# A change to a kernel

A Trainium2 kernel in raw Bass. Each change is traced through the code before it is run; then its result is given, and at the end why.

## The inputs

From the reference program:

~~~python
D_MODEL = 1024
BATCH = 1
SEQ = 256
DEPTH = 2
GRID_W = 64
RMS_EPS = 1e-6
LB_FLOOR = 1e-12
MASK_VALUE = -1e30
A_DK = 128
A_DV = A_DK
A_WIDTH = D_MODEL // 2
A_HEADS = A_WIDTH // A_DK
HGRN_CHUNK = 32
B_DH = 64
B_WIDTH = D_MODEL - A_WIDTH
B_HEADS = B_WIDTH // B_DH
NA_KR = 8
NA_KC = 16
C_CONFIGS = ((128, 1), (512, 4), (2048, 16))
C_GROUPS = len(C_CONFIGS)
C_DH = 64
C_WIDTH = D_MODEL // 2
C_HPG = C_WIDTH // C_DH
ATTN_BLOCK = 128
POOL_WINDOWS = (2, 4, 8, 16)
POOL_CH = D_MODEL - C_WIDTH
POOL_GC = POOL_CH // len(POOL_WINDOWS)
D_FF = ((8 * D_MODEL // 3 + 255) // 256) * 256
FFN_CONV = 3
EVEN_IN = 5 * A_WIDTH + 3 * B_WIDTH
ODD_IN = 3 * C_GROUPS * C_WIDTH + POOL_CH
MIX_W = D_MODEL
N_EVEN = (DEPTH + 1) // 2
N_ODD = DEPTH // 2
kernel_name = 'hybrid_hgrn2_natten_dilated_pool_encoder'
F32 = jnp.float32
_drawn_inputs = setup_inputs
def setup_inputs(seed: int = 0) -> dict:
    key = jax.random.key(seed)
    ks = jax.random.split(key, 20)
    nrm = lambda k, shape, s=1.0: s * jax.random.normal(k, shape, F32)
    return {
        'x': nrm(ks[0], (BATCH, SEQ, D_MODEL)),
        'c': nrm(ks[1], (BATCH, D_MODEL)),
        'ada_w': nrm(ks[2], (DEPTH, D_MODEL, 6 * D_MODEL), 0.5 * D_MODEL ** -0.5),
        'ada_b': nrm(ks[3], (DEPTH, 6 * D_MODEL), 0.02),
        'norm_mix_g': 1.0 + nrm(ks[4], (DEPTH, D_MODEL), 0.1),
        'norm_ffn_g': 1.0 + nrm(ks[5], (DEPTH, D_MODEL), 0.1),
        'even_w_in': nrm(ks[6], (N_EVEN, D_MODEL, EVEN_IN), D_MODEL ** -0.5),
        'even_w_out': nrm(ks[7], (N_EVEN, MIX_W, D_MODEL), MIX_W ** -0.5),
        'hgrn_lb_logits': nrm(ks[8], (N_EVEN, A_WIDTH)),
        'hgrn_norm_g': 1.0 + nrm(ks[9], (N_EVEN, A_DV), 0.1),
        'na_rpb': nrm(ks[10], (N_EVEN, B_HEADS, 2 * NA_KR - 1, 2 * NA_KC - 1), 0.1),
        'odd_w_in': nrm(ks[11], (N_ODD, D_MODEL, ODD_IN), D_MODEL ** -0.5),
        'odd_w_out': nrm(ks[12], (N_ODD, MIX_W, D_MODEL), MIX_W ** -0.5),
        'pool_w': nrm(ks[13], (N_ODD, len(POOL_WINDOWS), POOL_GC, POOL_GC), POOL_GC ** -0.5),
        'pool_scale': 1.0 + nrm(ks[14], (N_ODD, POOL_CH), 0.1),
        'ffn_w_up': nrm(ks[15], (DEPTH, D_MODEL, 2 * D_FF), D_MODEL ** -0.5),
        'ffn_conv_w': nrm(ks[16], (DEPTH, FFN_CONV, D_FF), FFN_CONV ** -0.5),
        'ffn_conv_b': nrm(ks[17], (DEPTH, D_FF), 0.02),
        'ffn_w_down': nrm(ks[18], (DEPTH, D_FF, D_MODEL), D_FF ** -0.5),
        'final_norm_g': 1.0 + nrm(ks[19], (D_MODEL,), 0.1),
    }
def setup_inputs(seed=0):
    import zlib
    import numpy as np
    out = dict(_drawn_inputs(seed))
    spreads = {}
    factors = {'hgrn_norm_g': 3.635, 'na_rpb': 8.0, 'pool_scale': 3.041, 'ffn_conv_b': 8.0}
    for name, (base, spread) in spreads.items():
        noise = np.random.default_rng([zlib.crc32(name.encode()), seed]).standard_normal(out[name].shape)
        drawn = base * np.exp(spread * noise) if base else spread * noise
        out[name] = __import__('jax').numpy.asarray(drawn.astype(out[name].dtype))
    for name, factor in factors.items():
        out[name] = (out[name] * factor).astype(out[name].dtype)
    return out
~~~

## The kernel

This version passes the check below. Parts that the changes do not touch are left out, as marked.

~~~python
from contextlib import ExitStack
from functools import partial
import numpy as np
import concourse.bass as bass
from concourse import mybir
ALU = mybir.AluOpType
ACT = mybir.ActivationFunctionType
AX_X = mybir.AxisListType.X
F32 = mybir.dt.float32
F32R = mybir.dt.float32r
I32 = mybir.dt.int32
P = 128
D = 1024
T = 256
KT = D // P
# ... lines 16 to 19 left out
D_FF = 2816
FT = D_FF // P
GRID_W, NA_KR, NA_KC = 64, 8, 16
NA_HEADS, DH = 8, 64
# ... lines 24 to 27 left out
SCALE = DH ** -0.5
UNIT = 2048
RAW = 4
# ... lines 31 to 36 stand in the diff
HALVED = 4
EVEN = (10, 11, 12, 13, 14, 15, 2, 3, 4, 5, 0, 1, 6, 7, 8, 9)
# ... lines 39 to 42 left out
    return tuple(s for s in (2 * (p - NA_AT), 2 * (p - NA_AT) + 1) if 0 <= s < NA_STEPS)
ODD = (0, 2, 4, 6, 8, 10, 12, 14, 16, 18, 19, 1, 3, 5, 7, 9, 11, 13, 15, 17)
FIRST_HEADS, POOL_UNITS, LAST_SCORES = 9, 11, 17
# ... lines 46 to 51 left out
SB = 64
# ... lines 53 to 55 left out
RES = 4
STRIPS = 4
ROW = T + 2 * T // RES
C_ID, C_MEAN, C_EPS = 0, 128, 256
# ... lines 60 to 67 left out
V_C, V_ADAB = 0, 8
V_NMIX, V_NFFN, V_FIN, V_PSC, V_LB, V_HG, V_CB = 104, 120, 136, 144, 148, 152, 153
V_CW = 197
V_ALL = V_CW + 2 * 3 * FT
NORM_AT = (0, 11, 19, 30)
# ... lines 73 to 83 left out
    half, b = p // 64, p % 64
# ... lines 85 to 96 left out
    first = np.clip(c - NA_KC // 2, 0, GRID_W - NA_KC)
# ... lines 98 to 109 left out
def encoder(nc, x, c, ada_w, ada_b, norm_mix_g, norm_ffn_g, even_w_in, even_w_out, hgrn_lb_logits, hgrn_norm_g,
            na_rpb, odd_w_in, odd_w_out, pool_w, pool_scale, ffn_w_up, ffn_conv_w, ffn_conv_b, ffn_w_down,
            final_norm_g, consts_in, out):
    with ExitStack() as ctx:
        place = [(nc.sbuf_base + 63) // 64 * 64]
        def at(name, shape, dt, offset):
            return nc.alloc_sbuf_tensor_at(name, shape, dt, offset=offset)
# ... lines 117 to 123 left out
        def sem(name):
            return ctx.enter_context(nc.semaphore(name))
        w_raw = sb("w_raw", [P, RAW, UNIT])
        at_w = place[0]
        w_hi = sb("w_hi", [P, SPLIT, UNIT], F32R)
        w_lo = sb("w_lo", [P, SPLIT, UNIT], F32R)
        ada_raw = sb("ada_raw", [P, 2, 1024])
        mod_acc = sb("mod_acc", [P, 4096])
        xT = sb("xT", [P, KT, T])
# ... lines 133 to 136 left out
        mods = sb("mods", [P, 2, 48])
        gain = sb("gain", [P, 4, KT])
        rstd = sb("rstd", [P, T])
# ... lines 140 to 145 left out
        pstat = sb("pstat", [P, 4, 3, 2])
# ... lines 147 to 151 left out
        arena = place[0]
        assert arena + 69 * 1024 <= nc.sbuf_usable_end, (arena, nc.sbuf_usable_end)
        K = 1024
        squared = [at(f"squared{n}", [P, KT, T], F32, arena + first * K) for n, first in enumerate((60, 60, 60, 60))]
# ... lines 156 to 176 left out
        conv = at("conv", [P, 2, T], F32, arena + 44 * K)
        gated = at("gated", [P, 2, T], F32, arena + 46 * K)
        hid = at("hid", [P, 2, T], F32, arena + 48 * K)
        zo = at("zo", [P, N_OI, 512], F32, arena)
# ... lines 181 to 191 left out
        late_raw = at("late_raw", [P, 2, 1024], F32, arena + 52 * K)
        pool_hi = at("pool_hi", [P, KT // 2, T], F32R, arena + 56 * K)
# ... lines 194 to 199 stand in the diff
        big = ctx.enter_context(nc.psum_tensor("big", [P, 4, 512], F32))
        aux = ctx.enter_context(nc.psum_tensor("aux", [P, 2, 512], F32))
        halved_bank = [acc[:, 0], acc[:, 1], big[:, 0], big[:, 1]]
# ... lines 203 to 223 left out
        w_landed = [sem(f"w_landed{i}") for i in range(RAW)]
        s_hi, s_lo, w_used = sem("s_hi"), sem("s_lo"), sem("w_used")
# ... lines 226 to 233 left out
        gain_ready, norm_sq, norm_sum, rstd_ready, norm_mul, h_hi_ready, h_lo_ready = (
            sem("gain_ready"), sem("norm_sq"), sem("norm_sum"), sem("rstd_ready"), sem("norm_mul"), sem("h_hi_ready"),
# ... lines 236 to 241 stand in the diff
            sem("hid_lo_ready"))
# ... lines 243 to 259 left out
        def stream(eng, first, count, unroll, step):
            trips = count // unroll
            if trips > 1:
                with eng.Fori(0, trips) as i:
                    for j in range(unroll):
                        step(i, first + j)
            elif trips == 1:
                for j in range(unroll):
                    step(0, first + j)
            for j in range(trips * unroll, count):
                step(0, first + j)
# ... lines 271 to 281 left out
        def _(sp):
# ... lines 283 to 303 left out
            load_halves(2)
# ... lines 305 to 311 stand in the diff
                    dst = w_raw[:, slot, :].rearrange("p (k n) -> p k n", k=k)
                    for part in (slice(0, k // 2), slice(k // 2, k)):
                        sp.dma_start(dst[:, part, :], src[:, part, :]).then_inc(w_landed[slot], 16)
                else:
                    dst = w_raw[:, slot, :].rearrange("p (k h n) -> p k h n", k=KT, h=2)
                    for h in (0, 1):
                        sp.dma_start(dst[:, :, h, :], src[:, :, h, :]).then_inc(w_landed[slot], 16)
            def columns(w):
                return w.rearrange("(k p) n -> p k n", p=P)
            def project(w, first, count, skip=0):
                stream(sp, first + skip, count - skip, 4,
# ... lines 323 to 330 stand in the diff
                                                             .rearrange("u p k n -> p (u k) n")))
            def rest_tile(tile):
                sp.wait_ge(ada_used, ADA1 + tile - 1)
                k, q, slot = tile % KT, tile // KT, tile % 2
                sp.dma_start(ada_raw[:, slot, :], ada_w[0, k * P:(k + 1) * P, 2048 + q * 1024:3072 + q * 1024]).then_inc(
# ... lines 336 to 460 left out
        def _(act):
            def split_hi(i, n, parts=(0, 1)):
# ... lines 463 to 480 stand in the diff
                    rms_ready, 1)
            def norm(idx, shift):
                for k in range(KT):
                    act.wait_ge(norm_mul, (idx - 1) * KT + k + 1)
                    nc.scalar.activation(h_hi[:, k, :], work[:, k, :], ACT.Identity,
                                         bias=shift[:, k:k + 1]).then_inc(h_hi_ready, 1)
# ... lines 487 to 631 left out
            for b in (0, 1):
                act.wait_ge(gla_mean, b + 1)
                nc.scalar.activation(head_col[:, b, :], aux[:, b, 0:4], ACT.Sqrt,
                                     bias=consts[:, C_EPS:C_EPS + 1]).then_inc(gla_rms, 1)
            for b in (0, 1):
# ... lines 637 to 682 stand in the diff
                    act.wait_ge(turned, STEPS + r + 1)
                    if r >= 2:
                        act.wait_ge(attended, STEPS + r - 1)
                    nc.scalar.activation(cpt[:, r % 2, :], aux[:, r % 2, 0:ROW], ACT.Copy).then_inc(probs_kept, 1)
# ... lines 687 to 700 left out
            def heads_hi(half):
                act.wait_ge(out_placed, STEPS // 2 + 4 * (half + 1))
                nc.scalar.activation(h_hi[:, 2 * half:2 * half + 2, :], work[:, 2 * half:2 * half + 2, :],
                                     ACT.Copy).then_inc(h_hi_ready, 1)
# ... lines 705 to 711 stand in the diff
                        lane = slice(64 * side, 64 * side + 64)
                        for t in range(TT):
                            residue = (2 * t + side + (0 if u < 16 else 1)) % RES
                            ins = nc.scalar.activation(zo[lane, 14 + residue, u % 2 * 256:(u % 2 + 1) * 256],
                                                       acc[lane, p % 2, t * T:(t + 1) * T], ACT.Copy)
                    ins.then_inc(z_evicted, 1)
# ... lines 718 to 724 stand in the diff
                    dilated(s)
                if p == LAST_SCORES:
                    act.wait_ge(pool_mixed, 1)
                    for g in range(4):
                        nc.scalar.activation(work[:, 4 + g, :], big[:, g // 2, (g % 2) * T:(g % 2 + 1) * T], ACT.Copy,
                                             scale=vecs[:, V_PSC + g:V_PSC + g + 1]).then_inc(pool_taken, 1)
# ... lines 731 to 780 left out
        def _(dve):
# ... lines 782 to 786 left out
            def split_lo(i, n, parts=(0, 1), each=1):
                if isinstance(i, int) and n >= UNITS:
# ... lines 789 to 797 stand in the diff
                    before += ADA2 - ADA1 - ADA1_POOL
                dve.wait_ge(landed[slot], (i2 + t2 + 1 - before // 2) * 16)
                sums = mod_acc[:, q * 1024:(q + 1) * 1024]
                if fresh:
                    dve.tensor_scalar(sums, ada_raw[:, slot, :], cact[:, 0:1], None, ALU.mult).then_inc(ada_used, 1)
# ... lines 803 to 808 left out
            def take_mods(e, l, first, count, bank):
# ... lines 810 to 813 left out
                dve.tensor_tensor(by_strip(mods[:].rearrange("p l n -> p (l n)")[:, at:at + count]),
                                  bank[:, P:2 * P].rearrange("p (j r) -> p r j", j=STRIPS)[:, 0:count // STRIPS, :],
                                  by_strip(vecs[:, cols]), ALU.add).then_inc(mod_ready, 1)
                dve.wait_ge(mod_ready, e + 1)
            def make_gain(idx, l, first, v):
                dve.scalar_tensor_tensor(out=gain[:, idx, :], in0=mods[:, l, first:first + KT], scalar=1.0,
                                         in1=vecs[:, v:v + KT], op0=ALU.add, op1=ALU.mult).then_inc(gain_ready, 1)
# ... lines 821 to 831 stand in the diff
                    if step < KT:
                        dve.scalar_tensor_tensor(out=order(work[:, step, :])[0], in0=order(xT[:, step, :])[1],
                                                 scalar=gain[:, idx, step:step + 1], in1=order(by_token)[1], op0=ALU.mult,
                                                 op1=ALU.mult).then_inc(norm_mul, 1)
                    if step < LAG:
                        continue
                    k = step - LAG
                    dve.wait_ge(h_hi_ready, NORM_AT[idx] + k + 1)
                    dve.scalar_tensor_tensor(out=h_lo[:, k, :], in0=work[:, k, :], scalar=shift[:, k:k + 1],
                                             in1=h_hi[:, k, :].bitcast(F32), op0=ALU.add,
                                             op1=ALU.subtract).then_inc(h_lo_ready, 1)
# ... lines 843 to 1036 left out
            mixed_lo(MIX_AT[0] + 2, slice(0, 2))
            head_scaled(1)
# ... lines 1039 to 1044 stand in the diff
                        k = 2 * (n - first - 1)
                        dve.wait_ge(norm_sq, KT * 2 * l + k + 2)
# ... lines 1047 to 1049 left out
                    for g in (0, 1):
# ... lines 1051 to 1053 left out
                        else:
                            dve.wait_ge(w_used, n + 1)
                        dve.scalar_tensor_tensor(out=xT[:, k, :], in0=acc[:, bank, g * T:(g + 1) * T],
# ... lines 1057 to 1063 stand in the diff
                if j < 24:
# ... lines 1065 to 1072 left out
                else:
# ... lines 1074 to 1081 stand in the diff
                    def step(i, n):
                        u = n - first_up
# ... lines 1084 to 1099 stand in the diff
                        dve.tensor_tensor(hid_lo[:, bass.ds(i * 4 + u, 1), :].rearrange("p u n -> p (u n)"),
                                          hid[:, a, :],
                                          hid_hi[:, bass.ds(i * 4 + u, 1), :].rearrange("p u n -> p (u n)").bitcast(F32),
# ... lines 1103 to 1109 stand in the diff
                    for u in range(N_UP):
# ... lines 1111 to 1119 left out
                if l == 0:
# ... lines 1121 to 1126 stand in the diff
                for k in range(KT):
                    if k < KT - 1:
                        dve.wait_ge(down_summed, 4 * l + k // 2 + 1)
                    else:
                        dve.wait_ge(w_used, first_down + N_DN)
                    summed = acc[:, 0, 0:T] if k == KT - 1 else big[:, k // 2, (k % 2) * T:(k % 2 + 1) * T]
# ... lines 1133 to 1145 stand in the diff
                    dve.wait_ge(turned, STEPS + s - 3)
# ... lines 1147 to 1158 left out
            for p in range(N_OI):
                for s in BESIDE.get(p, ()):
                    dilated(s)
                if p == LAST_SCORES + 1:
# ... lines 1163 to 1169 stand in the diff
                    j += 1
# ... lines 1171 to 1205 left out
        def _(pe):
            def three(dst, w, h, start, stop, swap=False):
                for n, (a, b) in enumerate(((w[0], h[0]), (w[0], h[1]), (w[1], h[0]))):
                    lhsT, rhs = (b, a) if swap else (a, b)
                    ins = pe.matmul(dst, lhsT, rhs, start=start and n == 0, stop=stop and n == 2, skip_group_check=True)
# ... lines 1211 to 1217 stand in the diff
                return h_hi[:, k, :], h_lo[:, k, :]
            def feature_major(n, a, h_from=None, order=range(KT), per=1, beside=()):
                steps = [(k, g) for k in order for g in (0, 1)] if h_from is not None else \
                    [(k, g) for g in (0, 1) for k in range(KT)]
                for count, (k, g) in enumerate(steps):
# ... lines 1223 to 1229 stand in the diff
                        beside[BREAKS[len(beside)].index(count + 1)]()
                ins.then_inc(w_used, 1)
            def token_major(n, a, order=None, beside=()):
                for t in range(TT):
# ... lines 1234 to 1240 stand in the diff
                            beside[BREAKS[len(beside)].index(count)]()
                ins.then_inc(w_used, 1)
            def staggered(k, t):
                return (h_hi[:, k, 64:192], h_lo[:, k, 64:192]) if t == 0 else (wrap_hi[:, k, :], wrap_lo[:, k, :])
            def units(first, start, count, form, freed, freed_base, fresh=2, h_from=None):
                def step(i, n):
                    split_ready(i, 2, n)
                    if not isinstance(i, int) or n - first >= fresh:
                        pe.wait_ge(freed, i * (2 * freed_per) + (freed_base + (n - first) * freed_per - freed_per))
                    form(n, (n - first) % 2, **({"h_from": h_from} if h_from is not None and n == start else {}))
                freed_per = 2 if freed is x_updated else 1
                head = min(count, max(0, first + fresh - start))
                for n in range(start, start + head):
                    step(0, n)
                stream(pe, start + head, count - head, 2, step)
# ... lines 1256 to 1260 left out
            def spread_rstd(idx):
                pe.wait_ge(rstd_ready, idx + 1)
                for t in range(TT):
# ... lines 1264 to 1270 stand in the diff
                        pe.wait_ge(sq_summed, base + ADDED - 1)
                    else:
# ... lines 1273 to 1293 stand in the diff
                ins.then_inc(w_used, 1)
# ... lines 1295 to 1338 left out
            def half_unit(n, part):
                q, k0 = 2 * (n % 2) + part, KT // 2 * (n // 2)
                pe.wait_ge(s_lo, 2 * n + part + 1)
                for k in range(k0, k0 + KT // 2):
                    pe.wait_ge(h_lo_ready, NORM_AT[0] + k + 1)
# ... lines 1344 to 1350 stand in the diff
            normed_x(0, 3)
            pe.wait_ge(cact_ready, 1)
            pe.wait_ge(scale_summed, 1)
            columns_of(KT, range(4), aux[:, 1]).then_inc(scale_gathered, 1)
# ... lines 1355 to 1452 left out
            def part_of(n, u, ks, ready, first=False, last=False):
                split_ready(0, 2, n)
                pe.wait_ge(h_lo_ready, ready)
# ... lines 1456 to 1462 stand in the diff
                    ins.then_inc(w_used, 1)
# ... lines 1464 to 1539 left out
            part_of(EO, 0, (0, 1), MIX_AT[0] + 2)
# ... lines 1541 to 1548 stand in the diff
                    pe.wait_ge(hid_lo_ready, i * 4 + (l * FT + 2 * u + 2))
                    last = isinstance(i, int) and u == N_DN - 1
                    order = [(kk, g) for g in range(KT) for kk in (0, 1)] if last else \
                        [(kk, g) for kk in (0, 1) for g in range(KT)]
                    for kk, g in order:
                        hk = bass.ds(i * 4 + (2 * u + kk), 1)
# ... lines 1555 to 1561 stand in the diff
                            ins.then_inc(down_summed, 1)
                    ins.then_inc(w_used, 1)
# ... lines 1564 to 1574 left out
                down_unit(0, first_down + N_DN - 1)
# ... lines 1576 to 1582 stand in the diff
                    f = g * 4 + h // 2
# ... lines 1584 to 1655 left out
            def beside_unit(p):
                if p == LAST_SCORES:
                    return (pool_mix,)
                if p == LAST_SCORES + 1:
                    return (second_heads, next_scores)
# ... lines 1661 to 1670 stand in the diff
                elif 16 <= u < 18:
# ... lines 1672 to 1678 stand in the diff
                for count, k in enumerate(ks):
# ... lines 1680 to 1686 stand in the diff
            pe.wait_ge(z_evicted, N_EI + N_OI - 1)
# ... lines 1688 to 1759 left out
~~~

## The check

Each version is built for the chip and then run in the instruction-level simulator with its race detector on. The run must end, and the outputs must be finite and agree with the reference within bounds. A version can fail by a data race, a semaphore race, a deadlock, NaN or inf, wrong values, a read of memory that it has not written, or a refusal by the build. The simulator fills memory that was never written with NaN and refuses most reads of bytes that still belong to an earlier tile.

## Change 1, to the kernel above

~~~diff
--- before.py
+++ after.py
@@ -31,6 +31,14 @@
 SPLIT = 2
 EI, EO, UP0, DN0, OI, OO, UP1, DN1, UNITS = (0, 16, 20, 42, 53, 73, 77, 99, 110)
 N_EI, N_EO, N_UP, N_DN, N_OI, N_OO = 16, 4, FT, FT // 2, 20, 4
+WHOLE = (UP0, OI, UP1)
+SPLITS = tuple(n for n in range(UNITS) if n not in WHOLE)
+RAISED = (0, 6, 4, 6)
+RAISED_W = T + 1
+def split_index(n):
+    return n - sum(x < n for x in WHOLE)
+def half_slot(n):
+    return split_index(n) % SPLIT
 ADA1, ADA2, ADA3, ADA4, ADAS = 16, 40, 64, 88, 96
 ADA1_POOL = 20
 EVEN_TILES = (0, 2, 2, 2, 2, 2, 2, 2, 2, 2, 2, 1, 1, 1, 1, 0)
@@ -194,6 +202,8 @@
         pool_lo = at("pool_lo", [P, KT // 2, T], F32R, arena + 52 * K)
         late_home = [ada_raw[:, 0, :], ada_raw[:, 1, :], late_raw[:, 0, :], late_raw[:, 1, :]]
         late_slot = [j % 4 if j < 12 else j % 2 for j in range(24)]
+        raised = at("raised", [P, KT, 264], F32, arena + 32 * K)
+        whole_shift = pstat[:, 0, 0, :]
         fin = work[:, 0:KT // 2, :].rearrange("p k t -> p (k t)").rearrange("p (k f) -> p k f", f=P)
         y_tok = at("y_tok", [P, TT, D], F32, arena + 52 * K)
         acc = ctx.enter_context(nc.psum_tensor("acc", [P, 2, 512], F32))
@@ -236,6 +246,9 @@
             sem("h_lo_ready"))
         rms_ready, gla_rms, rstd_spread = sem("rms_ready"), sem("gla_rms"), sem("rstd_spread")
         sq_added, half_used, sq_summed, fin_ready = sem("sq_added"), sem("half_used"), sem("sq_summed"), sem("fin_ready")
+        raised_early, raised_late, shift_placed = sem("raised_early"), sem("raised_late"), sem("shift_placed")
+        whole_scaled, whole_shifted, whole_ready = sem("whole_scaled"), sem("whole_shifted"), sem("whole_ready")
+        rstd_kept = sem("rstd_kept")
         z_evicted, x_updated, dve_chain = sem("z_evicted"), sem("x_updated"), sem("dve_chain")
         conv_mid, conv_taps, silu_ready, hid_ready, hid_hi_ready, hid_lo_ready = (
             sem("conv_mid"), sem("conv_taps"), sem("silu_ready"), sem("hid_ready"), sem("hid_hi_ready"),
@@ -305,7 +318,10 @@
             load_halves(3)
             def load(i, n, src, halves_of="k"):
                 if not (isinstance(i, int) and 4 * i + n < RAW):
-                    sp.wait_ge(s_lo, i * 8 + 2 * (n - RAW + 1))
+                    if n - RAW in WHOLE:
+                        sp.wait_ge(w_used, n - RAW + 1)
+                    else:
+                        sp.wait_ge(s_lo, i * 8 + 2 * split_index(n - RAW) + 2)
                 slot = n % RAW
                 if halves_of == "k":
                     k = src.shape[1]
@@ -323,8 +339,10 @@
                        lambda i, n: load(i, n, columns(w)[:, :, bass.ds(i * 1024 + (n - first) * 256, 256)]))
             def up(l, first):
                 w = ffn_w_up[l].rearrange("(k p) (h n) -> p k h n", p=P, h=2)
-                stream(sp, first, N_UP, 4,
-                       lambda i, n: load(i, n, w[:, :, :, bass.ds(i * 512 + (n - first) * P, P)], "h"))
+                step = lambda i, n: load(i, n, w[:, :, :, bass.ds(i * 512 + (n - first) * P, P)], "h")
+                for n in range(first, first + RAW + 1):
+                    step(0, n)
+                stream(sp, first + RAW + 1, N_UP - RAW - 1, 4, step)
             def down(l, first):
                 w = ffn_w_down[l].rearrange("(u k p) n -> u p k n", p=P, k=2)
                 stream(sp, first, N_DN, 4, lambda i, n: load(i, n, w[bass.ds(i * 4 + (n - first), 1)]
@@ -463,18 +481,35 @@
                 if isinstance(i, int) and n >= UNITS:
                     return
                 if not isinstance(i, int) or n >= SPLIT:
-                    act.wait_ge(w_used, i * 4 + n - SPLIT + 1)
+                    act.wait_ge(w_used, i * 4 + SPLITS[split_index(n) - SPLIT] + 1)
                 if isinstance(i, int) and n > 0 or not isinstance(i, int):
                     act.wait_ge(w_landed[n % RAW], (i + n // RAW + (1 if n % RAW else 0)) * 32)
                 for half in parts:
                     if isinstance(i, int) and n == 0:
                         act.wait_ge(first_landed[half], 16)
                     part = slice(half * UNIT // 2, (half + 1) * UNIT // 2)
-                    nc.scalar.activation(w_hi[:, n % SPLIT, part], w_raw[:, n % RAW, part], ACT.Copy).then_inc(s_hi, 1)
+                    nc.scalar.activation(w_hi[:, half_slot(n), part], w_raw[:, n % RAW, part], ACT.Copy).then_inc(s_hi, 1)
             def squares(idx, first=0, last=KT):
                 for k in range(first, last):
                     act.wait_ge(x_updated, KT * (idx - 1) + k + 1)
                     nc.scalar.activation(squared[idx - 1][:, k, :], xT[:, k, :], ACT.Square).then_inc(norm_sq, 1)
+            def square(idx, k):
+                act.wait_ge(x_updated, KT * (idx - 1) + k + 1)
+                nc.scalar.activation(squared[idx - 1][:, k, :], xT[:, k, :], ACT.Square).then_inc(norm_sq, 1)
+            def raise_x(idx, k, order=lambda a: (a, a)):
+                act.wait_ge(x_updated, KT * (idx - 1) + k + 1)
+                act.wait_ge(gain_ready, idx + 1)
+                nc.scalar.activation(order(raised[:, k, 0:T])[0], order(xT[:, k, :])[1], ACT.Copy,
+                                     scale=gain[:, idx, k:k + 1]).then_inc(raised_early, 1)
+            def keep_rstd(idx, order=lambda a: (a, a)):
+                act.wait_ge(rstd_spread, idx)
+                nc.scalar.activation(order(rstd[:])[0], order(aux[:, 0, T:2 * T])[1], ACT.Copy).then_inc(rstd_kept, 1)
+            def whole_shifts(idx, n, scale):
+                act.wait_ge(w_used, n + 1)
+                nc.scalar.activation(whole_shift.unsqueeze(2), big[:, 0:2, T:T + 1], ACT.Copy, scale=scale).then_inc(
+                    whole_shifted, 1)
+                act.wait_ge(whole_shifted, idx)
+                act.wait_ge(whole_scaled, idx)
             def rms(idx):
                 act.wait_ge(norm_sum, idx)
                 nc.scalar.activation(rcol[:, idx, :], aux[:, 0, 0:TT], ACT.Sqrt, bias=consts[:, C_EPS:C_EPS + 1]).then_inc(
@@ -637,46 +672,63 @@
                 act.wait_ge(gla_normed, b + 1)
                 nc.scalar.activation(h_hi[:, 2 * b:2 * b + 2, :], work[:, 2 * b:2 * b + 2, :], ACT.Copy).then_inc(h_hi_ready, 1)
             def out_projection(first, idx):
-                for n in range(first, first + N_EO):
-                    if n < first + N_EO - 1:
-                        split_hi(0, n + SPLIT)
-                    if n < first + N_EO - 1:
-                        k = 2 * (n - first)
-                        act.wait_ge(x_updated, KT * (idx - 1) + k + 2)
-                        nc.scalar.activation(squared[idx - 1][:, k:k + 2, :], xT[:, k:k + 2, :], ACT.Square).then_inc(norm_sq, 2)
-                    else:
-                        squares(idx, KT - 2, KT)
+                for n in range(first, first + N_EO - 1):
+                    split_hi(0, n + SPLIT + (1 if n + SPLIT == first + N_EO else 0))
+                    k = 2 * (n - first)
+                    act.wait_ge(x_updated, KT * (idx - 1) + k + 2)
+                    nc.scalar.activation(squared[idx - 1][:, k:k + 2, :], xT[:, k:k + 2, :], ACT.Square).then_inc(norm_sq, 2)
+                    raise_x(idx, k)
+                    raise_x(idx, k + 1)
+                squares(idx, KT - 2, KT)
+                split_hi(0, first + N_EO + 2)
                 rms(idx)
-                split_hi(0, first + N_EO - 1 + SPLIT)
             def ffn(l, first_up, first_down, idx):
+                keep_rstd(idx)
                 norm(idx, mods[:, l, 24:32])
+                whole_shifts(idx, first_up, 1.0)
+                for g in (0, 1):
+                    nc.scalar.activation(big[:, g, 0:T], big[:, g, 0:T], ACT.Identity,
+                                         bias=whole_shift[:, g:g + 1]).then_inc(whole_ready, 1)
+                act.wait_ge(whole_ready, l * 2 + 2)
                 def up_step(i, n):
                     u = n - first_up
                     a = u % 2
                     nu = i * 4 + (l * FT + u)
+                    whole = isinstance(i, int) and u == 0
                     if u % 4 == 0:
                         preload(ACT.Silu)
                     act.wait_ge(w_used, i * 4 + n + 1)
-                    nc.scalar.activation(conv[:, a, :], acc[:, a, 0:T], ACT.Identity,
+                    nc.scalar.activation(conv[:, a, :], big[:, 0, 0:T] if whole else acc[:, a, 0:T], ACT.Identity,
                                          bias=vecs[:, bass.ds(i * 4 + (V_CB + l * FT + u), 1)],
                                          scale=vecs[:, bass.ds(i * 4 + (V_CW + l * 3 * FT + FT + u), 1)]
                                          ).then_inc(conv_mid, 1)
-                    split_hi(i, n + SPLIT, (0,))
+                    if not whole:
+                        split_hi(i, n + SPLIT, (0,))
                     act.wait_ge(conv_taps, nu * 2 + 2)
                     nc.scalar.activation(gated[:, a, :], conv[:, a, :], ACT.Silu).then_inc(silu_ready, 1)
-                    split_hi(i, n + SPLIT, (1,))
+                    if not whole:
+                        split_hi(i, n + SPLIT, (1,))
                     act.wait_ge(hid_ready, nu + 1)
                     nc.scalar.activation(hid_hi[:, bass.ds(i * 4 + u, 1), :].rearrange("p u n -> p (u n)"),
                                          hid[:, a, :], ACT.Copy).then_inc(hid_hi_ready, 1)
-                stream(act, first_up, N_UP, 4, up_step)
+                up_step(0, first_up)
+                stream(act, first_up + 1, N_UP - 1, 4, up_step)
                 preload(ACT.Sqrt)
-                stream(act, first_down, N_DN - (1 if l == 0 else SPLIT), 4, lambda i, n: split_hi(i, n + SPLIT))
+                stream(act, first_down, N_DN - SPLIT, 4, lambda i, n: split_hi(i, n + SPLIT))
+                if l == 0:
+                    split_hi(0, OI + 1)
             out_projection(EO, 1)
             ffn(0, UP0, DN0, 1)
-            squares(2)
+            by_residue_of_token = lambda a: (a.rearrange("p (r b) -> p b r", r=RES), a.rearrange("p (b r) -> p b r", r=RES))
+            for k in range(KT):
+                square(2, k)
+                if k < RAISED[2]:
+                    raise_x(2, k, by_residue_of_token)
             rms(2)
-            split_hi(0, OI + 1)
+            split_hi(0, OI + 2, (0,))
+            keep_rstd(2, by_residue_of_token)
             norm(2, mods[:, 1, 0:8])
+            split_hi(0, OI + 2, (1,))
             by_residue = lambda a: a.rearrange("p (b r) -> p r b", r=RES)
             def dil_copy(r):
                 if 0 <= r < STEPS:
@@ -705,7 +757,13 @@
             def odd_step(p):
                 n, u, bank = OI + p, ODD[p], acc[:, p % 2, :]
                 act.wait_ge(w_used, n + 1)
-                if u < 14:
+                if p == 0:
+                    whole_shifts(2, OI, SCALE)
+                    for g in (0, 1):
+                        ins = nc.scalar.activation(zo[:, u, g * T:(g + 1) * T], big[:, g, 0:T], ACT.Identity,
+                                                   bias=whole_shift[:, g:g + 1])
+                    ins.then_inc(z_evicted, 1)
+                elif u < 14:
                     nc.scalar.activation(zo[:, u, :], bank, ACT.Copy, scale=SCALE if u < 6 else 1.0).then_inc(z_evicted, 1)
                 elif u < 18:
                     for side in (0, 1):
@@ -718,7 +776,7 @@
                 else:
                     nc.scalar.activation(zo[:, u, :].rearrange("p (g b r) -> p g r b", g=2, r=RES),
                                          bank.rearrange("p (g r b) -> p g r b", g=2, r=RES), ACT.Copy).then_inc(z_evicted, 1)
-                if p < N_OI - 1:
+                if 0 < p < N_OI - 1:
                     split_hi(0, n + SPLIT)
             for p in range(N_OI):
                 for s in BESIDE.get(p, ()):
@@ -789,9 +847,9 @@
                     return
                 for half in parts:
                     part = slice(half * UNIT // 2, (half + 1) * UNIT // 2)
-                    dve.wait_ge(s_hi, i * 8 + 2 * n + half + 1)
-                    dve.tensor_tensor(w_lo[:, n % SPLIT, part], w_raw[:, n % RAW, part],
-                                      w_hi[:, n % SPLIT, part].bitcast(F32), ALU.subtract).then_inc(s_lo, each)
+                    dve.wait_ge(s_hi, i * 8 + 2 * split_index(n) + half + 1)
+                    dve.tensor_tensor(w_lo[:, half_slot(n), part], w_raw[:, n % RAW, part],
+                                      w_hi[:, half_slot(n), part].bitcast(F32), ALU.subtract).then_inc(s_lo, each)
             def add_tile(k, q, slot, i2, t2, landed=ada_landed, before=ADA1, apart=0, fresh=False):
                 dve.wait_ge(ada_used, i2 * 2 + 2 * t2 + slot - apart)
                 if before == ADA1 and t2 >= ADA2 // 2:
@@ -821,11 +879,25 @@
             def reciprocal_rms(idx):
                 dve.wait_ge(rms_ready, idx + 1)
                 dve.reciprocal(rcol[:, idx, :], rcol[:, idx, :]).then_inc(rstd_ready, 1)
-                if idx:
-                    dve.wait_ge(rstd_spread, idx)
+            def place_shift(shift):
+                dve.tensor_copy(raised[:, :, T:T + 1], shift.unsqueeze(2)).then_inc(shift_placed, 1)
+            def raise_x(idx, order=lambda a: (a, a)):
+                for k in range(RAISED[idx], KT):
+                    dve.wait_ge(x_updated, KT * (idx - 1) + k + 1)
+                    dve.tensor_scalar(order(raised[:, k, 0:T])[0], order(xT[:, k, :])[1], gain[:, idx, k:k + 1], None,
+                                      ALU.mult).then_inc(raised_late, 1)
+            def scale_whole(idx, n, scale):
+                dve.wait_ge(w_used, n + 1)
+                dve.wait_ge(rstd_kept, idx)
+                for g in (0, 1):
+                    ins = dve.scalar_tensor_tensor(out=big[:, g, 0:T], in0=big[:, g, 0:T], scalar=scale, in1=rstd[:],
+                                                   op0=ALU.mult, op1=ALU.mult)
+                ins.then_inc(whole_scaled, 1)
             LAG = 2
-            def norm(idx, shift, order=lambda a: (a, a)):
+            def norm(idx, shift, order=lambda a: (a, a), meanwhile=lambda: None):
                 reciprocal_rms(idx)
+                meanwhile()
+                dve.wait_ge(rstd_spread, idx)
                 dve.wait_ge(gain_ready, idx + 1)
                 by_token = aux[:, 0, T:2 * T]
                 for step in range(KT + LAG):
@@ -1039,6 +1111,7 @@
             mixed_lo(MIX_AT[0] + 3, slice(2, 4))
             def out_projection(l, first):
                 sq = squared[2 * l]
+                place_shift(mods[:, l, 24:32])
                 for n in range(first, first + N_EO):
                     last = n == first + N_EO - 1
                     if n >= first + 2:
@@ -1057,7 +1130,9 @@
                                                  scalar=mods[:, l, 16 + k:17 + k], in1=xT[:, k, :], op0=ALU.mult,
                                                  op1=ALU.add).then_inc(x_updated, 1)
                     if not last:
-                        split_lo(0, n + SPLIT)
+                        split_lo(0, n + SPLIT + (1 if n + SPLIT == first + N_EO else 0))
+                raise_x(2 * l + 1)
+                split_lo(0, first + N_EO + 2, (0,))
             def late_tile(j):
                 k, q = (j // 3, j % 3) if j < 24 else (j - 24, 3)
                 dve.wait_ge(ada_used, ADA3 + j - (0 if j > 24 else 1))
@@ -1074,8 +1149,8 @@
                     ins = dve.scalar_tensor_tensor(out=sums, in0=home, scalar=cact[:, k:k + 1], in1=sums, op0=ALU.mult, op1=ALU.add)
                 ins.then_inc(ada_used, 1)
             def ffn(l, first_up, first_down, idx):
-                norm(idx, mods[:, l, 24:32])
-                split_lo(0, first_up + 1)
+                norm(idx, mods[:, l, 24:32], meanwhile=lambda: split_lo(0, first_up + 2, (1,)))
+                scale_whole(idx, first_up, 1.0)
                 if l == 0:
                     dve.wait_ge(acc_zeroed, 1)
                 def up_step(adding):
@@ -1084,16 +1159,20 @@
                         a = u % 2
                         nu = i * 4 + (l * FT + u)
                         tap = lambda j: vecs[:, bass.ds(i * 4 + (V_CW + l * 3 * FT + j * FT + u), 1)]
+                        whole = isinstance(i, int) and u == 0
+                        gate, value = (big[:, 0, 0:T], big[:, 1, 0:T]) if whole else (acc[:, a, 0:T], acc[:, a, T:2 * T])
                         dve.wait_ge(conv_mid, nu + 1)
-                        dve.scalar_tensor_tensor(out=conv[:, a, 1:T], in0=acc[:, a, 0:T - 1], scalar=tap(0),
+                        dve.scalar_tensor_tensor(out=conv[:, a, 1:T], in0=gate[:, 0:T - 1], scalar=tap(0),
                                                  in1=conv[:, a, 1:T], op0=ALU.mult, op1=ALU.add).then_inc(conv_taps, 1)
                         dve.wait_ge(conv_taps, nu * 2 + 1)
-                        dve.scalar_tensor_tensor(out=conv[:, a, 0:T - 1], in0=acc[:, a, 1:T], scalar=tap(2),
+                        dve.scalar_tensor_tensor(out=conv[:, a, 0:T - 1], in0=gate[:, 1:T], scalar=tap(2),
                                                  in1=conv[:, a, 0:T - 1], op0=ALU.mult, op1=ALU.add).then_inc(conv_taps, 1)
-                        split_lo(i, n + SPLIT, (0,), each=1)
+                        if not whole:
+                            split_lo(i, n + SPLIT, (0,), each=1)
                         dve.wait_ge(silu_ready, nu + 1)
-                        dve.tensor_tensor(hid[:, a, :], gated[:, a, :], acc[:, a, T:2 * T], ALU.mult).then_inc(hid_ready, 1)
-                        split_lo(i, n + SPLIT, (1,), each=1)
+                        dve.tensor_tensor(hid[:, a, :], gated[:, a, :], value, ALU.mult).then_inc(hid_ready, 1)
+                        if not whole:
+                            split_lo(i, n + SPLIT, (1,), each=1)
                         if adding:
                             add_tile(i * 2 + u // 2, u % 2, u % 2, i * 2, ADA2 // 2 + u // 2, apart=1)
                         dve.wait_ge(hid_hi_ready, nu + 1)
@@ -1103,7 +1182,8 @@
                                           ALU.subtract).then_inc(hid_lo_ready, 1)
                     return step
                 if l == 0:
-                    stream(dve, first_up, 16, 4, up_step(True))
+                    up_step(True)(0, first_up)
+                    stream(dve, first_up + 1, 15, 4, up_step(True))
                     for n in range(first_up + 16, first_up + N_UP):
                         up_step(False)(0, n)
                 else:
@@ -1121,6 +1201,7 @@
                     keep_mods(2, aux[:, 1])
                     take_mods(2, 0, 40, 24, aux[:, 1])
                     make_gain(2, 1, 8, V_NMIX + KT)
+                    place_shift(mods[:, 1, 0:8])
                 else:
                     keep_mods(4, aux[:, 1])
                     take_mods(4, 1, 40, 8, aux[:, 1])
@@ -1133,13 +1214,14 @@
                     dve.scalar_tensor_tensor(out=xT[:, k, :], in0=summed,
                                              scalar=mods[:, l, 40 + k:41 + k], in1=xT[:, k, :], op0=ALU.mult,
                                              op1=ALU.add).then_inc(x_updated, 1)
-                if l == 0:
-                    split_lo(0, OI)
             out_projection(0, EO)
             ffn(0, UP0, DN0, 1)
-            norm(2, mods[:, 1, 0:8], order=lambda a: (a.rearrange("p (r b) -> p b r", r=RES),
-                                                      a.rearrange("p (b r) -> p b r", r=RES)))
-            split_lo(0, OI + 1)
+            by_residue = lambda a: (a.rearrange("p (r b) -> p b r", r=RES), a.rearrange("p (b r) -> p b r", r=RES))
+            raise_x(2, by_residue)
+            split_lo(0, OI + 1, (0,))
+            norm(2, mods[:, 1, 0:8], by_residue, lambda: split_lo(0, OI + 1, (1,)))
+            split_lo(0, OI + 2)
+            scale_whole(2, OI, SCALE)
             def dil_shifted(s):
                 dve.wait_ge(scored, STEPS + s + 1)
                 if s >= 4:
@@ -1163,7 +1245,7 @@
                     dil_shifted(8)
                     dil_scaled(7)
                     dil_shifted(9)
-                if p < FIRST_HEADS:
+                if 0 < p < FIRST_HEADS:
                     split_lo(0, OI + p + SPLIT)
                 for _ in range(LATE_TILES[p]):
                     late_tile(j)
@@ -1211,7 +1293,7 @@
                 return ins
             BREAKS = ((), (8,), (5, 10))
             def split_ready(i, per, n):
-                pe.wait_ge(s_lo, i * (2 * per) + 2 * n + 2)
+                pe.wait_ge(s_lo, i * (2 * per) + 2 * split_index(n) + 2)
             def h_of(n, k):
                 if isinstance(n, int) and OO <= n < OO + N_OO and k >= KT // 2:
                     return pool_hi[:, k - KT // 2, :], pool_lo[:, k - KT // 2, :]
@@ -1223,7 +1305,7 @@
                     if h_from is not None and count % (2 * per) == 0:
                         pe.wait_ge(h_lo_ready, h_from + count // (2 * per) + 1)
                     cols = slice(k * 256 + g * P, k * 256 + (g + 1) * P)
-                    ins = three(acc[:, a, g * T:(g + 1) * T], (w_hi[:, n % SPLIT, cols], w_lo[:, n % SPLIT, cols]),
+                    ins = three(acc[:, a, g * T:(g + 1) * T], (w_hi[:, half_slot(n), cols], w_lo[:, half_slot(n), cols]),
                                 h_of(n, k), count == 0 if h_from is not None else k == 0,
                                 count >= len(steps) - 2 if h_from is not None else k == KT - 1)
                     if count + 1 in BREAKS[len(beside)]:
@@ -1234,7 +1316,7 @@
                     for k in range(KT):
                         cols = slice(k * 256, (k + 1) * 256)
                         hk = order(k, t) if order else (h_hi[:, k, t * P:(t + 1) * P], h_lo[:, k, t * P:(t + 1) * P])
-                        ins = three(acc[:, a, t * T:(t + 1) * T], (w_hi[:, n % SPLIT, cols], w_lo[:, n % SPLIT, cols]),
+                        ins = three(acc[:, a, t * T:(t + 1) * T], (w_hi[:, half_slot(n), cols], w_lo[:, half_slot(n), cols]),
                                     hk, k == 0, k == KT - 1, swap=True)
                         count = t * KT + k + 1
                         if count in BREAKS[len(beside)]:
@@ -1264,7 +1346,7 @@
                     ins = pe.matmul(aux[:, 0, T + t * P:T + (t + 1) * P], rcol[:, idx, t:t + 1].to_broadcast([P, P]), ident,
                                     start=t == 0, stop=True, skip_group_check=True)
                 ins.then_inc(rstd_spread, 1)
-            def norm_sum_down(idx, base):
+            def norm_mean_down(idx, base):
                 rest = list(range(ADDED, KT))
                 for n, k in enumerate(rest[:-1] + [0] + rest[-1:]):
                     if k == 0:
@@ -1273,21 +1355,38 @@
                         pe.wait_ge(norm_sq, KT * (idx - 1) + k + 1)
                     ins = token_sum(idx, k, n == 0, n == len(rest))
                 ins.then_inc(norm_sum, 1)
-                spread_rstd(idx)
-            def norm_sum_of_sums(idx, l):
+            def whole_unit(idx, n, means):
+                pe.wait_ge(w_landed[n % RAW], (n // RAW + (1 if n % RAW else 0)) * 32)
+                pe.wait_ge(shift_placed, idx)
+                if idx == 2:
+                    pe.wait_ge(x_updated, KT + 4)
+                for k in range(KT):
+                    if k < RAISED[idx]:
+                        pe.wait_ge(raised_early, sum(RAISED[1:idx]) + k + 1)
+                    else:
+                        pe.wait_ge(raised_late, sum(KT - r for r in RAISED[1:idx]) + k - RAISED[idx] + 1)
+                    for g in (0, 1):
+                        if (k, g) == (1, 0):
+                            means()
+                        if (k, g) == (2, 1):
+                            spread_rstd(idx)
+                        cols = slice(k * 256 + g * P, k * 256 + (g + 1) * P)
+                        ins = pe.matmul(big[:, g, 0:RAISED_W], w_raw[:, n % RAW, cols], raised[:, k, 0:RAISED_W],
+                                        start=k == 0, stop=k == KT - 1, skip_group_check=True)
+                ins.then_inc(w_used, 1)
+            def norm_mean_of_sums(idx, l):
                 pe.wait_ge(sq_added, 2 * l + 2)
                 for n, k in enumerate((0, 1, KT - 2, KT - 1)):
                     pe.wait_ge(norm_sq, KT * (idx - 1) + k + 1)
                     ins = token_sum(idx, k, n == 0, n == 3)
                 ins.then_inc(norm_sum, 1)
-                spread_rstd(idx)
             def last_of(n, a):
                 for g in (0, 1):
                     if g:
                         pe.wait_ge(x_updated, (KT if n < OO else 3 * KT) - 2)
                     for k in range(KT):
                         cols = slice(k * 256 + g * P, k * 256 + (g + 1) * P)
-                        ins = three(acc[:, (a + g) % 2, g * T:(g + 1) * T], (w_hi[:, n % SPLIT, cols], w_lo[:, n % SPLIT, cols]),
+                        ins = three(acc[:, (a + g) % 2, g * T:(g + 1) * T], (w_hi[:, half_slot(n), cols], w_lo[:, half_slot(n), cols]),
                                     h_of(n, k), k == 0, k == KT - 1)
                     if g == 0:
                         ins.then_inc(half_used, 1)
@@ -1344,7 +1443,7 @@
                     for g in (0, 1):
                         at0 = part * UNIT // 2 + (k - k0) * 256 + g * P
                         cols = slice(at0, at0 + P)
-                        ins = three(halved_bank[q][:, g * T:(g + 1) * T], (w_hi[:, n % SPLIT, cols], w_lo[:, n % SPLIT, cols]),
+                        ins = three(halved_bank[q][:, g * T:(g + 1) * T], (w_hi[:, half_slot(n), cols], w_lo[:, half_slot(n), cols]),
                                     (h_hi[:, k, :], h_lo[:, k, :]), k == 0 and g == 0, k == KT - 1)
                 if part:
                     ins.then_inc(w_used, 1)
@@ -1456,7 +1555,7 @@
                 for count, k in enumerate(ks):
                     for g in (0, 1):
                         cols = slice(k * 256 + g * P, k * 256 + (g + 1) * P)
-                        ins = three(acc[:, u, g * T:(g + 1) * T], (w_hi[:, n % SPLIT, cols], w_lo[:, n % SPLIT, cols]),
+                        ins = three(acc[:, u, g * T:(g + 1) * T], (w_hi[:, half_slot(n), cols], w_lo[:, half_slot(n), cols]),
                                     (h_hi[:, k, :], h_lo[:, k, :]), first and count == 0 and g == 0,
                                     last and count == len(ks) - 1)
                 if last:
@@ -1541,8 +1640,8 @@
             part_of(EO, 0, (2, 3), MIX_AT[0] + 3, last=True)
             part_of(EO + 1, 1, (0, 1, 2, 3), MIX_AT[0] + 3, last=True)
             def ffn(l, first_up, first_down, idx):
-                norm_sum_of_sums(idx, l)
-                units(first_up, first_up, N_UP, feature_major, hid_ready, l * FT, h_from=NORM_AT[idx])
+                whole_unit(idx, first_up, partial(norm_mean_of_sums, idx, l))
+                units(first_up, first_up + 1, N_UP - 1, feature_major, hid_ready, l * FT, fresh=3, h_from=NORM_AT[idx])
                 def down_unit(i, n):
                     split_ready(i, 2, n)
                     u = n - first_down
@@ -1555,7 +1654,7 @@
                         hh = [a[:, hk, :].rearrange("p u n -> p (u n)") for a in (hid_hi, hid_lo)]
                         cols = slice(kk * D + g * P, kk * D + (g + 1) * P)
                         ins = three(acc[:, 0, 0:T] if g == KT - 1 else big[:, g // 2, (g % 2) * T:(g % 2 + 1) * T],
-                                    (w_hi[:, n % SPLIT, cols], w_lo[:, n % SPLIT, cols]), hh,
+                                    (w_hi[:, half_slot(n), cols], w_lo[:, half_slot(n), cols]), hh,
                                     isinstance(i, int) and u == 0 and kk == 0 and (g % 2 == 0 or g == KT - 1),
                                     last and kk == 1)
                         if last and kk and g in (1, 3, 5, 6):
@@ -1576,7 +1675,7 @@
             for u in (2, 3):
                 units(EO, EO + u, 1, feature_major if u == 2 else last_of, x_updated, 0)
             ffn(0, UP0, DN0, 1)
-            norm_sum_down(2, 0)
+            whole_unit(2, OI, partial(norm_mean_down, 2, 0))
             def dil_scores(h, t):
                 lanes = (slice(0, DH), slice(DH, 2 * DH))
                 def rows(lane, first, g, tok0, tokens):
@@ -1661,10 +1760,10 @@
                 if p == LAST_SCORES + 2:
                     return (last_of_first_heads, third_scores)
                 return tuple(partial(dilated, s) for s in BESIDE.get(p, ()))
-            for p, u in enumerate(ODD):
+            for p, u in list(enumerate(ODD))[1:]:
                 n = OI + p
                 split_ready(0, 2, n)
-                if p >= 2:
+                if p >= 3:
                     pe.wait_ge(z_evicted, N_EI + p - 1)
                 if 12 <= u < 16:
                     token_major(n, p % 2, beside=beside_unit(p))
@@ -1672,7 +1771,7 @@
                     pe.wait_ge(wrapped, 4)
                     token_major(n, p % 2, staggered, beside=beside_unit(p))
                 else:
-                    feature_major(n, p % 2, NORM_AT[2] if p == 0 else None, beside=beside_unit(p))
+                    feature_major(n, p % 2, NORM_AT[2] if p == 1 else None, beside=beside_unit(p))
             def odd_part(u, ks, first=False, last=False):
                 n = OO + u
                 split_ready(0, 2, n)
@@ -1680,7 +1779,7 @@
                     pe.wait_ge(h_lo_ready, MIX_AT[1] + (1 if k >= KT // 2 else 2 + k // 2))
                     for g in (0, 1):
                         cols = slice(k * 256 + g * P, k * 256 + (g + 1) * P)
-                        ins = three(acc[:, u, g * T:(g + 1) * T], (w_hi[:, n % SPLIT, cols], w_lo[:, n % SPLIT, cols]),
+                        ins = three(acc[:, u, g * T:(g + 1) * T], (w_hi[:, half_slot(n), cols], w_lo[:, half_slot(n), cols]),
                                     h_of(n, k), first and count == 0 and g == 0, last and count == len(ks) - 1)
                 if last:
                     ins.then_inc(w_used, 1)
~~~

### Trace

1. Hunks in order.
- Constants: `WHOLE = (20, 53, 77)`, `SPLITS`, `split_index`, `half_slot`, `RAISED`.
- Buffers: `raised` [P,8,264] at arena+32K, and `whole_shift` = `pstat[:, 0, 0, :]`.
- Seven semaphores.
- SP: `load` waits on `w_used` for a whole unit; `up` unrolls its first five loads.
- ACT: `split_hi` renumbered; `raise_x`, `keep_rstd`, `whole_shifts` added; `out_projection`, `ffn`, the start of layer 1 and `odd_step` changed.
- DVE: `split_lo` renumbered; `place_shift`, `raise_x`, `scale_whole`, `meanwhile` added; the first up step peeled.
- PE: `whole_unit` writes `big[:, 0:2]`; mean and spread move inside it; `w_hi`/`w_lo` are indexed by `half_slot`; units start one later.

2. Split ring around UP0. The ACT loop over n=16,17,18 splits 18, 19, 21, then `split_hi(0, 22)`. Split indices are 18, 19, 20, 21 and half slots 0, 1, 0, 1. Unit 21 waits `w_used` >= SPLITS[18]+1 = 19, and unit 22 waits 20. DVE splits in the same order, so the `s_hi` and `s_lo` counts agree. PE's unit 21 waits `s_lo` >= 42, which is 21 split units.

3. Up loop. ACT runs 20 alone, then 21..24 with i=0..4, then 41. At n=21 unit 23 is split: index 22, SPLITS[20]=21, wait 22. At i=4, n=24 it is unit 42, wait 16+24+1=41, meaning unit 40 is used; both have the same half slot. In the down loop nine steps split 44..52. Unit 54 has index 52 and waits for unit 51. Unit 55 waits `w_used` >= 53. No slot is overwritten early.

4. SP. Unit 24 goes in slot 0 after 20: `n - RAW in WHOLE` gives `w_used` >= 21. The stream then starts at 25 with previous occupants 21..37, none whole. UP1's unit 81 is in the unrolled part. Could unit 57 enter a register loop? With i=1, n=53 through `project`, it would wait on `s_lo` >= 106 instead of `w_used` >= 54, and slot 1 would be overwritten while PE reads it. The OI load call is left out. `ODD` is a permuted column order, which `project`'s affine address cannot give, so an integer-i load is likely, but that is unseen. OO has four units, which through `project` would be one unrolled trip.

5. Deadlock question at idx 1. PE at k=0 needs `raised_early` >= 1 and `shift_placed` >= 1, both made during out projection. At (1,0) it needs `norm_sq` and `sq_added`, neither of which depends on unit 20. ACT's `split_hi(0, 22)` before `rms` waits for unit 19 and for its own load, not for unit 20. DVE does `raise_x` for k=6,7, half of `split_lo`, the reciprocal, then `split_lo` half 1; only afterwards does it wait on `rstd_spread`. PE's spread needs `rstd_ready` only. No cycle.
`raised_early` totals are 6, 10, 16 against sum(RAISED[1:idx]) = 0, 6, 10. `raised_late` totals are 2, 6, 8 against 0, 2, 6. They agree.
At idx 2, DVE's `split_lo(0, OI + 1, ...)` needs the split ACT issued before its squares. DVE's `split_lo(0, OI + 2)` needs both halves, the second issued by ACT after its norm; DVE's norm is then past.

6. Space and lifetime of `raised`. It takes 8*264*4 = 8448 bytes, 32K to 40.25K. `zo` spans 0..40K, so units 16..19 overlap it. Their evictions follow `w_used` >= 54 on ACT, after PE's last read. `hid_hi` and `hid_lo` are unseen; 22K each would fill 0..44K, so the last-read tiles matter. If one is at 22K, its tile 18 starts at 40960, and `raised[:, 7, T]` is at byte 41184, inside it. Does `place_shift(mods[:, 1, 0:8])` precede PE's down unit 9? It follows `take_mods(2, ...)`, which needs a PE gather. The place of PE's work for `take_mods` is left out, though the last `down_unit` stands apart after those lines, consistent with some of it before unit 10 and after unit 9. Later raises follow `x_updated`, hence `down_summed` in unit 10, which reads tiles 20 and 21 from 42K up. The even layer's tenants of 32K..40K are not printed.

7. PE operands. `w_raw` and `raised` are both F32; 257 moving columns fit 512 and the output fits one bank. Columns `k * 256 + g * P` match both load layouts. Columns 256..263: only 256 is read, and `place_shift` writes it. At idx 2, `x_updated` >= 12 protects DVE's reads of `big` banks 0 and 1, since k=0..3 use them.

8. Arithmetic. W'(gain x) times `rstd`, plus W'shift, equals the old projection because RMS scaling is per token. At idx 2, `raised` and `rstd` are both residue-major, as `h` is, so unit 0 of `zo` keeps its order. Both terms carry `SCALE`. `scale_whole` has one PSUM input and the SBUF `rstd`, which is legal. The ACT in-place PSUM write is fp32. `whole_shift` is used as bias after `whole_shifted` >= idx, and DVE's value is finished by `whole_scaled` >= idx.

9. PE units with fresh=3: head 21 and 22 use acc 1 and 0, matching `u % 2`. Unit 23 waits `hid_ready` >= 2, u=1 finished. In odd, p=3 waits for N_EI+2 evictions, covering p=1. In the peeled DVE adding loop, u=1..4 advances by four per trip and the `k` of `add_tile` by two, so `add_tile` stays affine. `whole_ready` reaches 2 and then 4, as waited.

10. Bank question. `whole_shifts` reads `big[:, 0:2, T:T + 1]` after only `w_used`, while DVE's `scale_whole` rewrites columns 0:T of the same banks after `w_used` and `rstd_kept`. The bytes are disjoint, yet nothing orders the two. `keep_rstd` and DVE's norm also read `aux` bank 0 together. The Trainium skill's PSUM page says any two engines on one bank and quadrant at once collide on the chip, reads included. This stays open: whether the simulator's detector counts ACT against DVE on disjoint columns, or two reads, is not shown. On bytes alone there is no race.

11. Gain and shift availability. ACT waits `gain_ready` >= idx+1. The printed DVE `ffn` makes no gain for its own idx before norm, so gain 1 is made earlier in left-out lines. `place_shift` follows its producer on DVE, and `take_mods` ends in its own `mod_ready` wait.

12. Weighing. Counts, slots and algebra close. The riskiest access is the whole unit's raw read of `w_raw`, closed by `sp.wait_ge(w_used, n - RAW + 1)` where the load index is an integer. The strongest fault candidate is the unordered ACT/DVE sharing of the `big` banks, a forecast of A if the detector works by bank for those engines. The likelier forecast is a pass.

Verdict before the run: it passes the check (chance of passing: 64 in 100).

### Result

The version failed with a data race.

~~~text
PsumBankConflict: PSUM bank conflict (core 0): DVE READ(aux) and the earlier Activation READ(aux) both use PSUM bank 6, partitions 0-31, and nothing orders them: the earlier instruction is Activation instruction #179 and engine DVE is only synchronized with Activation instructions through #178.
Prior Instruction I-1218 : ACT Activation wait:S[rstd_spread]>=1 out=[dt.float32@rstd_61_set:[[256, 128], [1, 256]]] in=[dt.float32@aux_set+256:[[1024, 128], [1, 256]], 0, 1, 0] func=ActivationFunctionType.Copy  update:S[rstd_kept]++1
Current Instruction I-2594 : DVE TensorScalarPtr wait:S[gain_ready]>=2 out=[dt.float32@work_55_set:[[2048, 128], [1, 256]]] in=[dt.float32@xT_54_set:[[2048, 128], [1, 256]], dt.float32@gain_60_set+8:[[32, 128], [1, 1]], dt.float32@aux_set+256:[[1024, 128], [1, 256]]] op0=AluOpType.mult reverse0=False op1=AluOpType.mult reverse1=False apply_transpose=False is_tensor_scalar_addr=False is_scalar_tensor_tensor=True is_tensor_tensor_scan=False negate_second_output=False  update:S[norm_mul]++1
~~~

## Trying a fix

Step 10 found it: Activation #179, `keep_rstd`, and DVE I-2594, `norm`'s multiply, read bank 6 unordered. `rstd_kept` must precede `norm`'s reads. The step's `big` sharing is the same slip, so `whole_shifts` must await `whole_scaled` before reading.

~~~diff
--- before.py
+++ after.py
@@ -507,8 +507,8 @@
             def whole_shifts(idx, n, scale):
                 act.wait_ge(w_used, n + 1)
+                act.wait_ge(whole_scaled, idx)
                 nc.scalar.activation(whole_shift.unsqueeze(2), big[:, 0:2, T:T + 1], ACT.Copy, scale=scale).then_inc(
                     whole_shifted, 1)
                 act.wait_ge(whole_shifted, idx)
-                act.wait_ge(whole_scaled, idx)
             def rms(idx):
                 act.wait_ge(norm_sum, idx)
@@ -899,4 +899,5 @@
                 meanwhile()
                 dve.wait_ge(rstd_spread, idx)
+                dve.wait_ge(rstd_kept, idx)
                 dve.wait_ge(gain_ready, idx + 1)
                 by_token = aux[:, 0, T:2 * T]
~~~

Each shared bank is now handed from one engine to the other. `keep_rstd` precedes ACT's `norm` and needs only PE's spread; `scale_whole` needs nothing from `whole_shifts`, so no cycle appears. Counts 1, 2, 3 match. The risk left is a later fault the first one hid, such as `raised` over unseen arena tenants, or the unseen load of OI. Chance of passing: 76 in 100.

The patched version passed the check.

The run confirms the patch in the simulator; no chip ran it. It cures the fault: `norm` reads `aux` after ACT's copy, so that overlap is given up, as is any between `scale_whole` and ACT's shift read. The first try's "must" is too strong twice: either engine could go first, so long as one waits for the other. The `big` pair was never reported and its hunk was not tested alone.

## Why change 1 failed

The rule, from the message and the PSUM page, is that two engines on one bank and quadrant need an order, even for two reads at disjoint or equal columns. A common wait on PE's `rstd_spread` gives ACT and DVE none. Before the change, in the printed lines, only DVE's `norm` read the spread `rstd` from these columns. The page measured ScalarE-read with VectorE-read: error 1004 and mostly wrong reads. A chip is harmed whenever the two overlap.

The trace in hindsight. Step 10 reached the cause and left it open: "`keep_rstd` and DVE's norm also read `aux` bank 0 together." It doubted that disjoint bytes or two reads would count, and ended "On bytes alone there is no race." The page that step cited says reads are included. The waits were printed: both sides wait `rstd_spread`, and DVE waits `rstd_kept` only after the norm. That was enough to decide.

Step 12 then named only the `big` pair as the strongest candidate, left out the `aux` pair, and took a pass as likelier. By the same rule the `big` pair is a second fault: `whole_shifts` reads both banks while `scale_whole` may rewrite them. The patched version orders it, since ACT waits `whole_scaled` before its read. The check stopped before reporting that pair, so its view of it stays untested.

Step 5 found no cycle rightly, but tested `rstd_spread` for progress only, not for who else reads the bank behind it.

To carry over. When a change lets an engine read or write a PSUM bank that another engine also reads or writes, look for an order between the two accesses; a common wait on a third engine is not one. Two reads of one bank and quadrant by different engines conflict too when nothing orders them.
